# Two-layer network: mLSTM, then sliding-window attention, with AdaLN and gated FFN

A Trainium2 kernel in Tile, and a series of changes to it. Each change is traced through the code, then its result is given.

Activations for 768 tokens in two sequences are worked on in SBUF, and the projections split each fp32 operand into a `hi` and a `lo` part so that three PE matmuls per chunk form a product. Layer 0 runs `mlstm` and layer 1 runs `swa`; each is followed by an FFN whose up-projection is built from seven quarter products. Weights arrive by DMA mostly into `raw` tiles, ScalarE and VectorE split those of the projections into `whi` and `wlo`, and generators such as `adaln_v`, `adaln_g` and `project` are stepped between other products to fill idle engine time. Tiles of one tag share a fixed number of slots, while the FFN also keeps four fixed PSUM banks. The scheduler derives all semaphores from the traced order of reads and writes, and some blocks pin the order of named engines with `manual_schedule`.

## The inputs

The reference program's inputs, by name, type and shape:

~~~text
x_prompt: float32 [1, 256, 1024]
x_sample: float32 [1, 512, 1024]
c_prompt: float32 [1, 1024]
c_sample: float32 [1, 1024]
adaln_w: float32 [2, 1024, 6144]
adaln_b: float32 [2, 6144]
norm_g: float32 [2, 2, 1024]
mlstm_w_in: float32 [1, 1024, 4112]
mlstm_b_gate: float32 [1, 16]
mlstm_head_g: float32 [1, 4, 256]
mlstm_w_out: float32 [1, 1024, 1024]
attn_w_in: float32 [1, 1024, 1536]
attn_sink: float32 [1, 16]
attn_w_out: float32 [1, 1024, 1024]
rel_bias: float32 [32, 16]
ffn_w_up: float32 [2, 1024, 5632]
ffn_conv_w: float32 [2, 3, 5632]
ffn_conv_b: float32 [2, 5632]
ffn_w_down: float32 [2, 2816, 1024]
final_g: float32 [1024]
~~~

## The kernel

This version passes the check below. Parts that the changes do not touch are left out, as marked.

~~~python
from contextlib import ExitStack, contextmanager
import numpy as np
import concourse.bacc as bacc
import concourse.bass as bass
import concourse.tile as tile
from concourse import mybir
from concourse.bass_utils import run_bass_kernel_spmd
F32 = mybir.dt.float32
R = mybir.dt.float32r
AF = mybir.ActivationFunctionType
ALU = mybir.AluOpType
P = 128
D = 1024
KC = D // P
T = 768
SEQS = ((256, 768), (0, 256))
SAMPLE, PROMPT = (256, 768, 0), (0, 256, 1)
RANGES = ((256, 512, 0), (512, 768, 0), PROMPT)
H = T // 2
HALVES = ((0, H, None), (H, T, None))
GAP = 4
TG = T + GAP
DEPTH = 2
FF = 2816
FC = FF // P
NPART = FC // 2
EPS = 1e-6
LAG = 3
GROUP = 3
AHEAD = 6
HELD = float("inf")
BIG = 1.0e30
WINDOW = 128
NG = 0
AB = NG + 32
CW = AB + 96
CB = CW + 264
HG = CB + 88
FG = HG + 8
SK = FG + 8
BG = SK + 16
CT = BG + 2
NCST = CT + 16
ID = 0
MF = ID + P
MB = MF + P
OH = MB + P
NKC = OH + 512
U_MIN = 0
U_MOUT = 16
U_AIN = 20
U_AOUT = 26
U_FFN = 30
N_UNITS = U_FFN + DEPTH * NPART * 3
PAIRED = (0, 4, 1, 5, 2, 6, 3, 7)
def col(t):
    return t + (GAP if t >= 256 else 0)
def pieces(c0, c1):
    return [(max(c0, s0), min(c1, s1), q) for q, (s0, s1) in enumerate(SEQS) if max(c0, s0) < min(c1, s1)]
class Norm:
    def __init__(self, net, xt, rng, apply, on_pe=2, last=False, adds=None):
        self.net, self.xt, self.rng, self.apply = net, xt, rng, apply
        self.adds = adds or net.nc.gpsimd
        self.n = rng[1] - rng[0]
        self.sums = []
        self.on_pe = on_pe
        self.last = last
    def x(self, c):
        return self.xt[c // 4][:, c % 4, self.rng[0] : self.rng[1]]
    def square(self, c):
        net = self.net
        sq = net.tmp([P, self.n])
        net.nc.scalar.activation(sq, self.x(c), AF.Square)
        self.sums.append(sq)
        if 2 <= len(self.sums) and self.count < KC - self.on_pe:
            acc = self.sums[0]
            self.adds.tensor_tensor(acc, acc, self.sums.pop(), ALU.add)
        self.count += 1
    count = 0
    def stages(self):
# ... lines 81 to 87 left out
        r = net.nt.tile([P, nb], F32, tag="nr", name=net.nm("nr"), bufs=3)
# ... lines 89 to 96 left out
        for b in range(nb):
            net.mm(pr[:, b * P : (b + 1) * P], r[:, b : b + 1].to_broadcast([P, P]), net.ident, True, True)
        yield from self.apply(self.x, pr, self.rng)
    def run(self):
        for c in range(KC):
            self.square(c)
        for _ in self.stages():
            pass
class Net:
    def __init__(self, tc, ctx, io):
        self.tc, self.nc, self.io = tc, tc.nc, io
        pool = lambda n, **k: ctx.enter_context(tc.tile_pool(name=n, bufs=1, **k))
        self.cp = pool("consts")
        self.hp = pool("acts")
        self.stg = pool("stage")
        self.big = pool("big")
        self.nt = pool("normtmp")
        self.psp = pool("psum", space=bass.MemoryType.PSUM)
        self.dp = pool("scratch", space=bass.MemoryType.DRAM)
        self.turn = 0
        self.n = 0
        self.fill = iter(())
        self.pend = []
        self.early = {}
    def start(self, rng, gen):
        self.pend.append([next(gen), rng, gen])
    def tick(self, us):
        for p in list(self.pend):
            if p[0] is not HELD:
                p[0] -= us
            if p[0] <= 0:
                p[0] = next(p[2], None)
                if p[0] is None:
                    self.pend.remove(p)
    def advance(self, rng, until=None):
        for p in list(self.pend):
            while p[1] == rng and p[0] != until:
                p[0] = next(p[2], None)
                if p[0] is None:
                    self.pend.remove(p)
                if until is None:
                    break
    def take(self, rng):
        (p,) = [p for p in self.pend if p[1] == rng]
        self.pend.remove(p)
        return p[2]
    def ready(self, rng):
        for p in list(self.pend):
            if p[1][0] < rng[1] and rng[0] < p[1][1]:
                for _ in p[2]:
                    pass
                self.pend.remove(p)
    def nm(self, s):
        self.n += 1
        return f"{s}_{self.n}"
    @contextmanager
    def banks(self, fixed):
        with self.tc.tile_pool(name="ps", bufs=1, space=bass.MemoryType.PSUM) as self.pb:
            self.bank = [self.pb.tile([P, 512], F32, name=self.nm("ps")) for _ in range(4)] if fixed else None
            yield
    def ps(self):
        if self.bank is None:
            return self.pb.tile([P, 512], F32, tag="ps", name=self.nm("ps"), bufs=4)
        self.turn += 1
        return self.bank[self.turn % 4]
    def pa(self):
        return self.psp.tile([P, 512], F32, tag="pa", name=self.nm("pa"), bufs=4)
    def slab(self, shape, dt=F32):
        return self.big.tile(shape, dt, tag="slab", name=self.nm("slab"), bufs=6)
    def tmp(self, shape, dt=F32):
        return self.nt.tile(shape, dt, tag="nt", name=self.nm("nt"), bufs=8)
    def cst(self, col, n=1):
        return self.cstt[:, col : col + n]
    def mm(self, out, lhsT, rhs, start, stop):
        self.nc.tensor.matmul(out, lhsT, rhs, start=start, stop=stop)
    def fp_copy_split(self, hi, lo, src, scale=None):
        nc = self.nc
        if scale is None:
            nc.scalar.copy(hi, src)
            return nc.vector.tensor_tensor(lo, src, hi.bitcast(F32), ALU.subtract)
        else:
            nc.scalar.activation(hi, src, AF.Copy, scale=scale)
            return nc.vector.scalar_tensor_tensor(lo, src, scale, hi.bitcast(F32), ALU.mult, ALU.subtract)
    def raw(self, src):
        t = self.stg.tile([P, 1024], F32, tag="raw", name=self.nm("raw"), bufs=5)
        self.nc.sync.dma_start(t, src)
        return t
    def load(self, u, h):
        return self.raw(self.io["w"][u, :, h * 1024 : (h + 1) * 1024])
    def split(self, src):
        hi = self.stg.tile([P, 1024], R, tag="whi", name=self.nm("whi"), bufs=3)
        lo = self.stg.tile([P, 1024], R, tag="wlo", name=self.nm("wlo"), bufs=3)
        self.fp_copy_split(hi, lo, src)
        return hi, lo
    def halves(self, u):
        for h in range(2):
            yield h, self.early.pop((u, h), None) or self.split(self.load(u, h))
    def prefetch(self, u):
        for h in range(2):
            self.early[u, h] = self.split(self.load(u, h))
    def step(self, gen, n=1):
        for _ in range(n):
            next(gen, None)
    def gemmT(self, w, q, act=None):
        for o in self.gemmT_steps(w, q, act):
            pass
        self.tick((5.2, 2.6)[q])
        return o
    def gemmT_steps(self, w, q, act=None):
        s0, s1 = SEQS[q]
        wh, wl = (t.rearrange("p (k m) -> p k m", k=KC) for t in w)
        ps = self.ps()
        o = ps[:, : s1 - s0]
        for k in range(KC):
            if act is None:
                ah, al = self.hh[:, k, s0:s1], self.hl[:, k, s0:s1]
            else:
                ah, al = act(k, s0, s1)
            self.mm(o, wh[:, k], ah, k == 0, False)
            self.mm(o, wh[:, k], al, False, False)
            self.mm(o, wl[:, k], ah, False, k == KC - 1)
            yield o
    def window(self, items):
# ... lines 220 to 251 left out
    def setup(self):
        nc, io, cp = self.nc, self.io, self.cp
        self.cstt = cp.tile([P, NCST], F32, name="cstt")
        nc.sync.dma_start(self.cstt, io["cst"])
        self.kct = cp.tile([P, 3 * P], F32, name="kct")
        nc.sync.dma_start(self.kct[:, :P], io["kc"][:, :P])
        self.ident = self.kct[:, ID : ID + P]
        self.ones = cp.tile([P, P], F32, name="ones")
        nc.vector.memset(self.ones, 1.0)
        self.inv = cp.tile([P, 2], F32, name="inv")
        nc.vector.memset(self.inv, 1.0 / D)
        self.mhalf = cp.tile([P, 8], F32, name="mhalf")
        nc.vector.memset(self.mhalf, -0.5)
        self.silc = cp.tile([P, KC, 32], F32, name="silc")
# ... lines 266 to 269 left out
        self.mod = [cp.tile([P, 48, 2], F32, name=f"mod{l}") for l in range(DEPTH)]
        self.gain = [[cp.tile([P, KC, 2], F32, name=f"gain{l}{i}") for i in range(2)] for l in range(DEPTH)]
        self.zh = self.hp.tile([P, 4, 4, H], R, name="zh")
        self.zl = self.hp.tile([P, 4, 4, H], R, name="zl")
        flat = lambda z: z.rearrange("p a b c -> p (a b c)").rearrange("p (k t) -> p k t", k=KC)
        self.hh, self.hl = flat(self.zh), flat(self.zl)
    def load_x(self, src, ranges=RANGES, xt=None):
        xt = xt or [self.slab([P, 4, T]) for _ in range(2)]
        for c0, c1, _ in ranges:
            for i in range(2):
                self.nc.sync.dma_start(xt[i][:, :, c0:c1], src[:, 4 * i : 4 * i + 4, c0:c1])
        return xt
    def save_x(self, xt, dst, rng):
        c0, c1, _ = rng
        for i in range(2):
            self.nc.sync.dma_start(dst[:, 4 * i : 4 * i + 4, c0:c1], xt[i][:, :, c0:c1])
    def adaln(self, l, th):
        nc = self.nc
        hold = None
        def fetch(i):
            nonlocal hold
            k, h = divmod(i, 2)
            c0 = th * 2048 + h * 1024
            src = self.io["adaln_w"][l, k * P : (k + 1) * P, c0 : c0 + 1024]
            if k < 2:
                return self.raw(src)
            z = (i - 4) % 3
            if z == 0:
                hold = self.slab([P, 3, 1024])
            nc.sync.dma_start(hold[:, z], src)
            return hold[:, z]
# ... lines 301 to 311 left out
        sb = self.stg.tile([P, 2, 256], F32, tag="raw", name=self.nm("sb"), bufs=5)
# ... lines 313 to 325 left out
        if th == 0:
            for s in range(2):
                nc.vector.scalar_tensor_tensor(
# ... lines 329 to 332 left out
                    ALU.add,
                    ALU.mult,
                )
        yield
    def adaln_g(self, l, grp):
        nc = self.nc
        fetch = lambda k: self.raw(
            self.io["adaln_w"][l, k * P : (k + 1) * P, grp * 1024 : (grp + 1) * 1024]
        )
        part = [fetch(0), fetch(1)]
        yield
        ps = self.ps()
        for k in range(0, KC, 2):
            with self.tc.manual_schedule(engines={mybir.EngineType.PE}):
                for z in (1, 0):
                    for g in range(4):
                        self.mm(
                            ps[32 * g : 32 * g + 32, :256], self.silc[:, k + z, :],
                            part[z][:, g * 256 : (g + 1) * 256], k + 1 - z == 0, k + 1 - z == KC - 1,
                        )
            if k < KC - 2:
                part = [fetch(k + 2), fetch(k + 3)]
                yield
                yield
        sb = self.stg.tile([P, 2, P], F32, tag="raw", name=self.nm("sb"), bufs=5)
        nc.vector.tensor_copy(sb[:, 0], ps[:, :P])
        nc.scalar.copy(sb[:, 1], ps[:, P : 2 * P])
        pt = self.ps()[:, : 2 * P]
        for b in range(2):
            nc.tensor.transpose(pt[:, b * P : (b + 1) * P], sb[:, b], self.ident)
        src = pt.rearrange("p (b g s) -> p g b s", b=2, g=4)
        dst = self.mod[l][:, grp * 8 : (grp + 1) * 8, :].rearrange("p (g b) s -> p g b s", g=4)
# ... lines 365 to 367 left out
        i = {1: 0, 4: 1}.get(grp)
        if i is not None:
            for s in range(2):
                nc.vector.scalar_tensor_tensor(
                    self.gain[l][i][:, :, s], self.mod[l][:, grp * 8 : (grp + 1) * 8, s], 1.0,
                    self.cst(NG + (2 * l + i) * 8, 8), ALU.add, ALU.mult,
                )
        yield
    def adaln_v(self, l, pool):
        nc = self.nc
        stt = nc.vector.scalar_tensor_tensor
        rows = [(grp, k) for grp in range(6) for k in range(KC)]
        fetch = lambda grp, k: self.raw(
            self.io["adaln_w"][l, k * P : (k + 1) * P, grp * 1024 : (grp + 1) * 1024]
        )
        raw = fetch(*rows[0])
        yield
        for grp, k in rows:
            if k == 0:
                acc = pool.tile([P, 2, 1024], F32, tag="ada", name=self.nm("ada"), bufs=1)
            row = raw
            if (grp, k) != rows[-1]:
                raw = fetch(*rows[grp * KC + k + 1])
            for s in range(2):
                w = self.silc[:, k, s : s + 1]
                if k == 0:
                    nc.vector.tensor_scalar(acc[:, s], row, w, None, ALU.mult)
                else:
                    stt(acc[:, s], row, w, acc[:, s], ALU.mult, ALU.add)
            if k < KC - 1:
                yield
                continue
            with self.tc.high_priority():
                ps = self.ps()
                for s in range(2):
                    for b in range(2):
                        r0 = 32 * (2 * s + b)
                        self.mm(ps[r0 : r0 + 32, :], self.ones[:, :32], acc[:, s, b * 512 : (b + 1) * 512], True, True)
            sb = self.stg.tile([P, 2, 256], F32, tag="raw", name=self.nm("sb"), bufs=5)
            sb = [sb[:, z] for z in range(2)]
            nc.vector.tensor_copy(sb[0], ps[:, :256])
            nc.scalar.copy(sb[1], ps[:, 256:])
            pt = self.ps()
            for t in range(4):
                nc.tensor.transpose(
                    pt[:, t * P : (t + 1) * P], sb[t // 2][:, (t % 2) * P : (t % 2 + 1) * P], self.ident
                )
            src = pt.rearrange("p (t g s) -> p g t s", t=4, g=4)[:, :, :, 0]
# ... lines 416 to 419 left out
            i = {1: 0, 4: 1}.get(grp)
            if i is not None:
                for s in range(2):
                    stt(
                        self.gain[l][i][:, :, s], self.mod[l][:, grp * 8 : (grp + 1) * 8, s], 1.0,
                        self.cst(NG + (2 * l + i) * 8, 8), ALU.add, ALU.mult,
                    )
            yield
    def modulated(self, l, i):
        nc = self.nc
        def apply(x, pr, rng):
            c0, c1, q = rng
            for c in range(KC):
                t = self.tmp([P, c1 - c0])
                sh = self.mod[l][:, 24 * i + c, q : q + 1]
                nc.vector.scalar_tensor_tensor(t, x(c), self.gain[l][i][:, c, q : q + 1], pr, ALU.mult, ALU.mult)
                hi, lo = self.hh[:, c, c0:c1], self.hl[:, c, c0:c1]
                nc.scalar.activation(hi, t, AF.Identity, bias=sh)
                nc.vector.scalar_tensor_tensor(lo, t, sh, hi.bitcast(F32), ALU.add, ALU.subtract)
            return ()
        return apply
    def scaled(self, x, pr, rng):
        for c in range(KC):
            self.nc.vector.tensor_tensor(x(c), x(c), pr, ALU.mult)
        return ()
    def modulate(self, xt, rng, l, i):
        c0, c1, q = rng
        for c in range(KC):
            x = xt[c // 4][:, c % 4, c0:c1]
            self.nc.vector.tensor_scalar(
                x, x, self.gain[l][i][:, c, q : q + 1], self.mod[l][:, 24 * i + c, q : q + 1], ALU.mult, ALU.add
            )
            self.fp_copy_split(self.hh[:, c, c0:c1], self.hl[:, c, c0:c1], x)
# ... lines 453 to 465 left out
    def resid(self, xt, o, l, gc, c, rng):
        c0, c1, q = rng
        x = xt[c // 4][:, c % 4, c0:c1]
        self.nc.vector.scalar_tensor_tensor(x, o, self.mod[l][:, gc + c, q : q + 1], x, ALU.mult, ALU.add)
    def out_proj(self, u0, act, xt, l, apply):
        def tiles():
            kept = []
# ... lines 473 to 484 left out
        for i, (z, c, w) in enumerate(tiles()):
# ... lines 486 to 494 left out
            if i % KC == KC - 1:
                self.start(HALVES[z], norms[z].stages())
    def product(self, o, w, act, c0, c1):
        wh, wl = (t.rearrange("p (k m) -> p k m", k=KC) for t in w)
        for k in range(KC):
            if act is None:
                ah, al = self.hh[:, k, c0:c1], self.hl[:, k, c0:c1]
            else:
                ah, al = act(k, c0, c1)
            self.mm(o, wh[:, k], ah, k == 0, False)
            self.mm(o, wh[:, k], al, False, False)
            self.mm(o, wl[:, k], ah, False, k == KC - 1)
    def mlstm(self, pool, gw, xt):
        nc, io = self.nc, self.io
        T6 = T // P
        G = 36
        A = self.slab([P, 4, T])
        B = self.slab([P, 4, T])
# ... lines 513 to 515 left out
        def gates(q, o):
            s0, s1 = SEQS[q]
            nc.scalar.activation(gi[:, s0:s1], o[0:G], AF.Identity, bias=self.cstt[0:G, BG : BG + 1])
            nc.scalar.activation(gf[:, s0:s1], o[64 : 64 + G], AF.Identity, bias=self.cstt[0:G, BG + 1 : BG + 2])
        def keep(t, i, c):
            def evac(q, o):
                s0, s1 = SEQS[q]
                self.fp_copy_split(t[:, 0, c, s0:s1], t[:, 1, c, s0:s1], o, (1.0 / 16.0, None)[i])
            return evac
# ... lines 525 to 549 left out
        md = self.dp.tile([G, T], F32, name="mrows")
        nc.sync.dma_start(md, M)
        aT = pool.tile([P, T6, G], F32, name="aT")
        eT = pool.tile([P, T6, G], F32, name="eT")
        def columns(src, dst):
            pt = self.pa()[:, : T6 * G]
            for t in range(T6):
                nc.tensor.transpose(pt[:, t * G : (t + 1) * G], src[:, t * P : (t + 1) * P], self.ident[0:G, 0:G])
            nc.vector.tensor_copy(dst, pt.rearrange("p (t g) -> p t g", g=G))
        hsT = [self.slab([P, 4, T]) for _ in range(2)]
        for h in range(4):
# ... lines 561 to 590 left out
                def evac(t, o):
                    self.fp_copy_split(v[:, 0, t, :256], v[:, 1, t, :256], o)
                    if t % 2 == 0:
                        self.step(self.fill)
                    elif h:
                        self.step(self.fillp)
# ... lines 597 to 602 left out
            for q, (s0, s1) in enumerate(SEQS):
                n = (s1 - s0) // P
                for j in range(n):
                    kj = s0 // P + j
                    ks = slice(kj * P, (kj + 1) * P)
                    S = self.pa()[:, : s1 - s0]
# ... lines 609 to 614 left out
                    E = pool.tile([P, 640], F32, tag="E", name=self.nm("E"), bufs=2)
# ... lines 616 to 622 left out
                    if j < n - 1:
                        act(E[:, nb + P : w], mb[:, 0, (kj + 1) * P : s1], AF.Exp, bias=af, scale=-1.0)
                    nc.vector.tensor_tensor(E[:, :nb], S[:, :nb], E[:, :nb], ALU.mult)
                    nc.vector.tensor_tensor(E[:, nb:w], S[:, j * P :], E[:, nb:w], ALU.mult)
                    if q == 0:
                        t = [pool.tile([P, 640], R, tag="PT", name=self.nm("PT"), bufs=8) for _ in range(2)]
                        self.fp_copy_split(t[0][:, :w], t[1][:, :w], E[:, :w])
                        pts[q, j, 0] = [x[:, nb:w] for x in t]
                        pts[q, j, 1] = [x[:, :nb] for x in t]
                    else:
                        for d, cols in ((0, slice(nb, w)), (1, slice(0, nb))):
                            m = cols.stop - cols.start
                            pts[q, j, d] = [self.tmp([P, m], R) for _ in range(2)]
                            self.fp_copy_split(*pts[q, j, d], E[:, cols])
            if h:
                v = values()
            if h == 0:
                nc.vector.tensor_tensor(F, F, M, ALU.add)
                nc.scalar.activation(F, F, AF.Exp, scale=-1.0)
                columns(F, eT)
            self.prefetch(U_MIN + (3 * h + 3, 12)[h == 3])
            ss = pool.tile([P, T6], F32, tag="ss", name=self.nm("ss"), bufs=2)
            for q, (s0, s1) in enumerate(SEQS):
                n = (s1 - s0) // P
                self.step(self.fillp, 2)
                hq = []
                for i in range(n):
                    ti = s0 // P + i
                    hs = pool.tile([P, 256], F32, tag="hs", name=self.nm("hs"), bufs=4)
                    hq.append(hs)
                    dn = pool.tile([P, 2], F32, tag="dn", name=self.nm("dn"), bufs=4)
                    out = []
                    for d in range(2):
                        o = self.pa()[:, :258]
                        js = range(0, i + 1) if d == 0 else range(i, n)
                        for j in js:
                            ph, pl = pts[q, j, d]
                            c0 = (i - j) * P if d == 0 else i * P
                            tj = s0 // P + j
                            self.mm(o, ph[:, c0 : c0 + P], v[:, 0, tj], j == js[0], False)
# ... lines 663 to 671 left out
                    sq = pool.tile([P, 256], F32, tag="sq", name=self.nm("sq"), bufs=1)
# ... lines 673 to 690 left out
        for u in range(4):
            for c, w in self.halves(U_MIN + 12 + u):
                ch = 2 * u + c
                for q, (s0, s1) in enumerate(SEQS):
                    o = self.gemmT(w, q)
                    self.step(self.fill)
                    sg = pool.tile([P, s1 - s0], F32, tag="E", name=self.nm("sg"), bufs=2)
# ... lines 698 to 701 left out
    def swa(self, pool):
        nc, io = self.nc, self.io
        oh = pool.tile([33, 512], F32, tag="t", name="oh", bufs=4)
        nc.sync.dma_start(oh, io["kc"][0:33, OH : OH + 512])
        rb = pool.tile([33, 16], F32, name="rb")
        nc.vector.memset(rb[32:33], 1.0)
        nc.sync.dma_start(rb[0:32], io["rel_bias"])
        def halves2(o, hh, ll, p0):
            src = o[p0 : p0 + 64]
            for b in (p0, 64 - p0):
                nc.scalar.copy(hh[b : b + 64], src)
            for b in (p0, 64 - p0):
                nc.vector.tensor_tensor(ll[b : b + 64], src, hh[p0 : p0 + 64].bitcast(F32), ALU.subtract)
        kk = [self.slab([P, 2, 2, T], R) for _ in range(2)]
        def keys(c):
            def evac(q, o):
                s0, s1 = SEQS[q]
                for e in range(2):
                    halves2(o, kk[c][:, e, 0, s0:s1], kk[c][:, e, 1, s0:s1], 64 * e)
            return evac
# ... lines 722 to 726 left out
            def evac(q, o):
                s0, s1 = SEQS[q]
                for e in range(2):
                    src = o[64 * e : 64 * e + 64]
                    hi = qt[64 * e : 64 * e + 64, 2 * c + e, s0:s1]
                    lo = qt[64 - 64 * e : 128 - 64 * e, 2 * c + e, s0:s1]
                    nc.scalar.activation(hi, src, AF.Copy, scale=0.125)
                    nc.vector.scalar_tensor_tensor(lo, src, 0.125, hi.bitcast(F32), ALU.mult, ALU.subtract)
# ... lines 735 to 741 left out
        bs = pool.tile([16, 512], F32, tag="t", name="bs", bufs=4)
        nc.scalar.copy(bs, pb)
        bd = self.dp.tile([16, 512], F32, name="brow")
        nc.sync.dma_start(bd, bs)
        v = pool.tile([P, T // P, 256], F32, name="vn")
        self.gemmN(U_AIN + 1, lambda t, o: nc.scalar.copy(v[:, t], o))
        att = [self.slab([P, 4, T]) for _ in range(2)]
        def weights():
            yield next(rest)[1]
            for u in range(1, 4):
                for _, w in self.halves(U_AIN + 2 + u):
                    yield w
        def project():
            ws = weights()
            nxt = next(ws)
            for j in range(1, 8):
                w, nxt = nxt, next(ws, None)
                evac = queries(j // 2, j % 2)
                for q in range(2):
                    for o in self.gemmT_steps(w, q):
                        yield
                    evac(q, o)
        def pack(c):
            for s0, s1 in SEQS:
                self.fp_copy_split(self.hh[:, c, s0:s1], self.hl[:, c, s0:s1], att[c // 4][:, c % 4, s0:s1])
# ... lines 767 to 781 left out
        def scores(b):
            j, kv = b.j, b.j // 2
            if j not in bias:
                bias[j] = []
                for e in range(2):
                    bt = pool.tile([P, 384], F32, tag="bt", name=self.nm("bt"), bufs=3)
# ... lines 788 to 795 left out
            K = b.K
            b.t = t = pool.tile([P, 2, 384], F32, tag="t", name=self.nm("t"), bufs=4)
            st = pool.tile([P, 8], F32, tag="st", name=self.nm("st"), bufs=6)
            rm, mx, sm, rd = (st[:, 2 * z : 2 * z + 2] for z in range(4))
            for e in range(2):
                S = self.pa()[:, :K]
# ... lines 802 to 821 left out
        def flip(b):
            b.pt = pool.tile([P, 2, 384], F32, tag="pt", name=self.nm("pt"), bufs=5)
            for e in range(2):
# ... lines 825 to 830 left out
                else:
                    nc.scalar.copy(b.pt[:, e, : b.K], pp)
        def values(b):
            j, kv = b.j, b.j // 2
            if b.i == 0:
                po[j, b.q] = self.ps()
            o = po[j, b.q]
            for kb in range(b.nk):
# ... lines 839 to 846 left out
            if b.i == b.n - 1:
                nc.scalar.copy(att[j // 4][:, j % 4, b.s0 : b.s1], o[:, : b.s1 - b.s0])
        fill = project()
        nb = len(blocks)
        packed = done = 0
        with self.tc.manual_schedule(engines={mybir.EngineType.PE}):
            for x in range(nb + LAG + 1):
                while done < min(113, AHEAD + (x + 1) * (113 - AHEAD) // 40):
                    next(fill, None)
                    done += 1
                if x < nb:
                    scores(blocks[x])
                if LAG <= x < nb + LAG:
                    flip(blocks[x - LAG])
                if x > LAG and (x - LAG) % GROUP == 0:
                    for b in blocks[x - LAG - GROUP : x - LAG]:
                        values(b)
                    if x >= 36 and b.i == b.n - 1 and b.q == 1:
                        while packed <= b.j:
                            pack(packed)
                            packed += 1
        return None
    B11, B21, T2, T3, T1, T4, B22 = range(7)
    def quarter(self, i):
        y = lambda z: z.rearrange("p j k t -> p (j k) t")
        if i < 2:
            return [[y(z)[:, 4 * i + k] for k in range(4)] for z in (self.yh, self.yl)]
        if i < 6:
            return [[y(z)[:, 4 * i - 8 + k] for k in range(4)] for z in (self.zh, self.zl)]
        return self.b22
    def combined(self, l, i, pool):
        nc = self.nc
        one = lambda dt: pool.tile([P, H], dt, tag="bq", name=self.nm("bq"), bufs=8)
        full = {}
        def put(j, k, src):
            hi, lo = self.quarter(j)
            return self.fp_copy_split(hi[k], lo[k], src)
        def modulate(b, c, x, pr, rng):
            c0, c1, _ = rng
            for p0, p1, q in pieces(c0, c1):
                s = slice(p0 - c0, p1 - c0)
                sh = self.mod[l][:, 24 * i + c, q : q + 1]
                nc.vector.scalar_tensor_tensor(
                    b[:, s], x(c)[:, s], self.gain[l][i][:, c, q : q + 1], pr[:, s], ALU.mult, ALU.mult
                )
                nc.scalar.activation(b[:, s], b[:, s], AF.Identity, bias=sh)
        def apply(x, pr, rng):
# ... lines 894 to 903 left out
            dsh = pool.tile([P, 4], F32, name="dsh")
# ... lines 905 to 907 left out
            def scale(c):
                stt(held[:, c], x(c), self.gain[l][i][:, c, q : q + 1], pr, ALU.mult, ALU.mult)
            late = []
            def put_late(j, k, src):
                hi, lo = self.quarter(j)
                nc.scalar.copy(hi[k], src)
                flush()
                late.append((lo[k], src, hi[k].bitcast(F32)))
            def flush():
                while late:
                    nc.vector.tensor_tensor(*late.pop(), ALU.subtract)
# ... lines 919 to 928 left out
            for k in range(4):
                stt(full[k], held[:, 4 + k], sh(4 + k), full[k], ALU.add, ALU.subtract)
                put_late(self.T2, k, full[k])
                yield HELD
# ... lines 933 to 937 left out
            for k in range(4):
                hi, lo = self.b22[0][k], self.b22[1][k]
                nc.scalar.activation(hi, held[:, 4 + k], AF.Identity, bias=sh(4 + k))
                flush()
                stt(lo, held[:, 4 + k], sh(4 + k), hi.bitcast(F32), ALU.add, ALU.subtract)
            yield HELD
            for k in range(4):
                stt(held[:, k], held[:, 4 + k], dsh[:, k : k + 1], held[:, k], ALU.add, ALU.subtract)
                put_late(self.T3, k, held[:, k])
                yield HELD
            flush()
            yield HELD
        return apply
    def quarters(self, o, w, j, start, low=None):
        hi, lo = self.quarter(j)
        wh, wl = (t.rearrange("p (k m) -> p k m", k=4) for t in w)
        mm = self.nc.tensor.matmul
        for k in range(4):
            mm(o, wh[:, k], hi[k], start=start and k == 0, stop=False, skip_group_check=True)
            mm(o, wh[:, k], lo[k], start=False, stop=False, skip_group_check=True)
            if not low:
                mm(o, wl[:, k], hi[k], start=False, stop=k == 3, skip_group_check=True)
        if low:
            low()
            for k in range(4):
                mm(o, wl[:, k], hi[k], start=False, stop=k == 3, skip_group_check=True)
        self.tick(2.1)
    def evict(self, r, o):
        for p0, p1, _ in pieces(0, H):
            self.nc.scalar.copy(r[:, col(p0) : col(p0) + p1 - p0], o[:, p0:p1])
    def outset(self, o, w, r1):
        part = lambda i: [t[:, 512 * i : 512 * (i + 1)] for t in w]
        self.quarters(o, part(0), self.B11, True)
        self.nc.scalar.copy(r1[:, col(H) :], o)
        yield
        self.quarters(o, part(1), self.B21, False)
        self.evict(r1, o)
    def pair(self, pool, u, bank, rows, rest=False, behind=None):
        nc = self.nc
        r1, r2 = rows
        rb, ra = (self.load(u, h) for h in (1, 0))
        q = [t[:, 512 * i : 512 * (i + 1)] for t in (ra, rb) for i in range(2)]
        tt = nc.gpsimd.tensor_tensor
        tt(q[2], q[2], q[3], ALU.add)
        if not rest:
            wa = self.split(ra)
        tt(q[0], q[2], q[0], ALU.subtract)
        tt(q[1], q[1], q[0], ALU.subtract)
        s1h, s1l = (pool.tile([P, 512], R, tag=t, name=self.nm(t), bufs=1) for t in ("s1h", "s1l"))
        part = lambda w, i: [t[:, 512 * i : 512 * (i + 1)] for t in w]
        fork = r1[:, col(H) :]
        if not rest:
            fork = a = bank(0)
            self.quarters(a, part(wa, 0), self.B11, True)
        self.fp_copy_split(s1h, s1l, q[2])
        tt(q[2], q[3], q[0], ALU.subtract)
        wc = self.split(ra)
        wb = self.split(rb)
        e, b = bank(1), bank(2)
        nc.scalar.copy(b, fork)
        p5 = self.tmp([P, H])
        def fifth():
            self.quarters(e, (s1h, s1l), self.T1, True)
            nc.scalar.copy(p5, e)
        if not rest:
            fifth()
        self.quarters(b, part(wc, 0), self.T2, False)
        d = bank(3)
        fork = nc.scalar.copy(d, b)
        if behind:
            with self.tc.issue_after(fork.ins):
                behind()
        if rest:
            fifth()
        else:
            self.quarters(a, part(wa, 1), self.B21, False)
            self.evict(r1, a)
        self.quarters(d, part(wb, 0), self.T3, False)
        u3 = self.tmp([P, H])
        nc.scalar.copy(u3, d)
        self.quarters(b, part(wc, 1), self.B22, False)
        nc.vector.tensor_tensor(r1[:, col(H) :], b, p5, ALU.add)
        nc.vector.tensor_tensor(r2[:, col(H) :], e, u3, ALU.add)
        self.quarters(d, part(wb, 1), self.T4, False)
        self.evict(r2, d)
    def prepare(self, u0, l):
        flat = [z.rearrange("p j k t -> p (j k t)") for z in (self.zh, self.zl)]
        place = lambda j: [z[:, j : j + 1024] for z in flat]
        ahead = [place(12 * H), place(4 * H)]
        wa = place(0)
        spare = None
        if l:
            spare = self.slab([P, 3072], R)
            wa = [spare[:, 1024 * (z + 1) : 1024 * (z + 2)] for z in range(2)]
        self.fp_copy_split(*wa, self.load(u0 + 1, 0))
# ... lines 1033 to 1035 left out
    def head(self, u0, last_tile, pool, urows, mark, early):
# ... lines 1037 to 1041 left out
        s1 = [
            [pool.tile([P, 512], R, tag=t, name=self.nm(t), bufs=1) for t in ("s1h", "s1l")],
# ... lines 1044 to 1056 left out
        def sums(i):
            tt = nc.vector.tensor_tensor
            s2, s4, s1_, a22 = q[i]
            tt(s1_, s1_, a22, ALU.add)
            nc.scalar.copy(s1[i][0], s1_)
            tt(s2, s1_, s2, ALU.subtract)
            tt(s4, s4, s2, ALU.subtract)
            tt(s1[i][1], s1_, s1[i][0].bitcast(F32), ALU.subtract)
            tt(s1_, a22, s2, ALU.subtract)
        def split(src, to=None):
            hi, lo = to or (self.stg.tile([P, 1024], R, tag=t, name=self.nm(t), bufs=3) for t in ("whi", "wlo"))
            nc.scalar.copy(hi, src)
            return (hi, lo), lambda: nc.vector.tensor_tensor(lo, src, hi.bitcast(F32), ALU.subtract)
# ... lines 1070 to 1115 left out
        step(2)
        nc.scalar.copy(p5[1], banks[1][0])
        wb[0], low = split(rb[0])
        (e, b, d), (e2, b2, d2) = banks
        (r1, r2), (r3, r4) = rows
        second_half = lambda r: r[:, col(H) :]
        self.quarters(b, part(wc[0], 0), self.T2, False)
        step(2)
        nc.scalar.copy(d, b)
        step()
        self.quarters(b2, part(wc[1], 0), self.T2, False)
        step()
        nc.scalar.copy(d2, b2)
        low()
        self.quarters(b, part(wc[0], 1), self.B22, False)
        step(2)
        wb[1], low = split(rb[1])
        step(3)
        self.quarters(b2, part(wc[1], 1), self.B22, False)
        self.quarters(d, part(wb[0], 0), self.T3, False)
        act = nc.scalar.copy(u3[0], d)
        self.quarters(d2, part(wb[1], 0), self.T3, False, low)
        dve = tt(second_half(r1), b, p5[0], ALU.add)
        nc.scalar.copy(u3[1], d2)
        tt(second_half(r2), e, u3[0], ALU.add)
        tt(second_half(r3), b2, p5[1], ALU.add)
        self.quarters(d, part(wb[0], 1), self.T4, False)
        self.evict(r2, d)
        tt(second_half(r4), e2, u3[1], ALU.add)
        self.quarters(d2, part(wb[1], 1), self.T4, False)
        self.evict(r4, d2)
        return act.ins, dve.ins
    def ffn(self, l, xt, pool, last_tile, apply, keep=None):
        nc = self.nc
        u0 = U_FFN + l * NPART * 3
        early = self.prepare(u0, l)
        next(last_tile)
        urows = [self.slab([P, 4, TG]) for _ in range(2)]
        for urow in urows:
            nc.gpsimd.memset(urow[:, :, 256 : 256 + GAP], 0.0)
        behind = []
        def conv(u, y, ch):
            cb = self.cst(CB + l * 44 + ch)
            w = lambda tap: self.cst(CW + (l * 44 + ch) * 3 + tap)
            nc.scalar.activation(y, u, AF.Identity, bias=cb, scale=w(1))
            stt = nc.vector.scalar_tensor_tensor
            stt(y[:, 1:], u[:, :-1], w(0), y[:, 1:], ALU.mult, ALU.add)
            stt(y[:, :-1], u[:, 1:], w(2), y[:, :-1], ALU.mult, ALU.add)
        held = []
        def silu(yrow):
            for j in range(2):
                nc.scalar.activation(yrow[:, j], yrow[:, j], AF.Silu)
        def product(yrow, g):
            for j in range(2):
                y = yrow[:, 2 + j]
                nc.gpsimd.tensor_tensor(y, y, yrow[:, j], ALU.mult)
                self.fp_copy_split(g[:, 0, j], g[:, 1, j], y)
        def up(p):
            urow = urows[0] if p == 0 else urows[1]
            fixed = lambda i: self.bank[i][:, :H]
            if p == 0:
                eng = mybir.EngineType
                self.ready(HALVES[0])
                with self.tc.manual_schedule(engines={eng.PE, eng.Activation, eng.DVE}):
                    behind[:] = self.head(u0, last_tile, pool, urows, mark, early)
            yrow = self.slab([P, 4, TG])
            g = self.slab([P, 2, 2, TG], R)
            for i in range(2):
                if p:
                    rows = [urow[:, 2 * i + j] for j in range(2)]
                    with ExitStack() as order:
                        for ins in behind[2 * i :] if p == 1 else ():
                            order.enter_context(self.tc.issue_after(ins))
                        other = p == i == 1
                        bank = lambda j: self.pa()[:, :H] if j == 1 and other else fixed(j)
                        self.pair(pool, u0 + 3 * p + i, bank, rows, p == 1, held.pop() if held else None)
                for j in range(2):
                    conv(urow[:, 2 * i + j], yrow[:, 2 * i + j], i * FC + 2 * p + j)
                if i == 0:
                    held.append(lambda: silu(yrow))
            if p:
                product(yrow, g)
            else:
                gate = held.pop()
                held.append(lambda: (gate(), product(yrow, g)))
            return g
        def mark(t):
            hi, _ = self.quarter(self.B11)
            self.mm(t, hi[0][:, :P], hi[0], True, True)
        def down(p, g):
            ws = (w for _, w in self.halves(u0 + 3 * p + 2))
            chunk = lambda w, i: [t[:, 512 * i : 512 * (i + 1)] for t in w]
            def tile(w, c, rng):
                s0, s1, _ = rng
                o = self.pa()[:, : s1 - s0]
                cs = slice(c % 4 * P, (c % 4 + 1) * P)
                for i in range(2):
                    wh, wl = chunk(w, i)
                    gh, gl = (g[:, z, i, col(s0) : col(s0) + s1 - s0] for z in range(2))
                    self.mm(o, wh[:, cs], gh, i == 0, False)
                    self.mm(o, wh[:, cs], gl, False, False)
                    self.mm(o, wl[:, cs], gh, False, i == 1)
                self.resid(xt, o, l, 40, c, rng)
            if p < NPART - 1:
# ... lines 1220 to 1242 left out
    def run(self):
        tc = self.tc
        self.setup()
        with self.banks(False), tc.tile_pool(name="mlstm", bufs=1) as pool:
            act = self.first(pool)
        xs = self.dp.tile([P, KC, T], F32, name="xs")
        for l in range(DEPTH):
            if l == 1:
                with self.banks(False), tc.tile_pool(name="swa", bufs=1) as pool:
                    act = self.swa(pool)
            with self.banks(True), tc.tile_pool(name="ffn", bufs=1) as pool:
                self.yh = pool.tile([P, 2, 4, H], R, name="yh")
                self.yl = pool.tile([P, 2, 4, H], R, name="yl")
# ... lines 1256 to 1277 left out
        def chain(*gens):
            for g in gens:
                yield from g
# ... lines 1281 to 1286 left out
def _colpack(a):
    a = a.reshape(a.shape[:-1] + (-1, P))
    return np.moveaxis(a, -1, 0).reshape(P, -1)
def _unit_T(w):
    return w.reshape(KC, P, 2, P).transpose(1, 2, 0, 3).reshape(P, 2048)
def _unit_N(w):
    return w.reshape(KC, P, 256).transpose(1, 0, 2).reshape(P, 2048)
def _unit_D(w):
    return w.reshape(2, P, 2, 512).transpose(1, 2, 0, 3).reshape(P, 2048)
def _buckets():
    out = np.zeros(511, np.int64)
    edges = [8, 12, 16, 23, 32, 46, 64, 91]
    for i in range(511):
        rel = i - 255
        n = abs(rel)
        b = n if n < 8 else 7 + sum(n >= e for e in edges)
        out[i] = b + (16 if rel > 0 else 0)
    return out
# ... lines 1305 to 1368 left out
def build(arr):
    from contextlib import ExitStack
    nc = bacc.Bacc("TRN2", target_bir_lowering=False, num_devices=1, dynamic_dma_scratch_size=1024)
    io = {
        n: nc.dram_tensor(f"in_{n}_dram", a.shape, mybir.dt.from_np(a.dtype), kind="ExternalInput").ap()
        for n, a in arr.items()
    }
    io["y"] = nc.dram_tensor("out_0_dram", (P, KC, T), F32, kind="ExternalOutput").ap()
# ... lines 1377 to 1379 left out
def kernel(**inputs):
    arr = _pack({n: np.asarray(a) for n, a in inputs.items()})
    nc = build(arr)
    r = run_bass_kernel_spmd(nc, [{f"in_{n}_dram": a for n, a in arr.items()}], core_ids=[0])
    y = r.results[0]["out_0_dram"].transpose(1, 0, 2).reshape(D, T).T
    return (
        np.ascontiguousarray(y[0:256]).reshape(1, 256, D),
        np.ascontiguousarray(y[256:768]).reshape(1, 512, D),
    )
~~~

## The check

Each version is built for the chip and then run in the instruction-level simulator with its race detector on. The run must end, and the outputs must be finite and agree with the reference within bounds. A version can fail by a data race (a PSUM bank conflict among them), a semaphore race, a deadlock, NaN or inf, wrong values, a read of memory that it has not written, or a refusal by the build. The simulator fills memory that was never written with NaN and refuses most reads of bytes that still belong to an earlier tile. Tile gives a tile its slot at its first write; tiles of one tag take their slots in the order in which the code first writes them, while other ready work may be reordered; a deadlock over slots is found when the kernel is built.

## Change 1, to the kernel above

~~~diff
--- before.py
+++ after.py
@@ -640,7 +640,6 @@
                 nc.vector.tensor_tensor(F, F, M, ALU.add)
                 nc.scalar.activation(F, F, AF.Exp, scale=-1.0)
                 columns(F, eT)
-            self.prefetch(U_MIN + (3 * h + 3, 12)[h == 3])
             ss = pool.tile([P, T6], F32, tag="ss", name=self.nm("ss"), bufs=2)
             for q, (s0, s1) in enumerate(SEQS):
                 n = (s1 - s0) // P
~~~

The change removes the `self.prefetch` call in `mlstm`, so `halves` loads and splits each of these units when it reaches it. Two things are to be checked: whether `halves` yields the right `hi` and `lo` for every unit once `self.early` lacks these entries, and whether the `raw`, `whi` and `wlo` tiles, first written in their new order among the `self.fill` steps, always obtain slots.

`halves` evaluates `self.early.pop((u, h), None) or self.split(self.load(u, h))`. Without an entry, `pop` returns `None` and the right side runs. `prefetch` stored that same expression for units 3, 6, 9 and 12, with `h` running 0 then 1 on both paths. The same 1024 columns of `io["w"]` therefore reach the same `hi` and `lo`.

A `raw` tile that `halves` loads has two readers, the `hi` copy and the `lo` subtraction in `split`, both traced right behind its DMA. Around it, `adaln_v` carries one row across a `yield` and `adaln_g` two, so with one load four of five slots are pending.

`halves` is a generator, so the second half is split only after the loop body has used the first. For unit 12 that body is two `gemmT` calls, 2 × 8 × 3 = 48 matmuls. One pair of `whi` and `wlo` is pending out of three slots. Every wait for these tags points at readers traced earlier, so no circle can close.

Verdict: it passes the check.

Result: the version passed the check.

## Change 2, to the kernel above

~~~diff
--- before.py
+++ after.py
@@ -397,12 +397,11 @@
             if k < KC - 1:
                 yield
                 continue
-            with self.tc.high_priority():
-                ps = self.ps()
-                for s in range(2):
-                    for b in range(2):
-                        r0 = 32 * (2 * s + b)
-                        self.mm(ps[r0 : r0 + 32, :], self.ones[:, :32], acc[:, s, b * 512 : (b + 1) * 512], True, True)
+            ps = self.ps()
+            for s in range(2):
+                for b in range(2):
+                    r0 = 32 * (2 * s + b)
+                    self.mm(ps[r0 : r0 + 32, :], self.ones[:, :32], acc[:, s, b * 512 : (b + 1) * 512], True, True)
             sb = self.stg.tile([P, 2, 256], F32, tag="raw", name=self.nm("sb"), bufs=5)
             sb = [sb[:, z] for z in range(2)]
             nc.vector.tensor_copy(sb[0], ps[:, :256])
@@ -1134,8 +1133,9 @@
         self.quarters(b2, part(wc[1], 1), self.B22, False)
         self.quarters(d, part(wb[0], 0), self.T3, False)
         act = nc.scalar.copy(u3[0], d)
-        self.quarters(d2, part(wb[1], 0), self.T3, False, low)
+        low()
         dve = tt(second_half(r1), b, p5[0], ALU.add)
+        self.quarters(d2, part(wb[1], 0), self.T3, False)
         nc.scalar.copy(u3[1], d2)
         tt(second_half(r2), e, u3[0], ALU.add)
         tt(second_half(r3), b2, p5[1], ALU.add)
~~~

The change drops `high_priority` around the `self.ones` matmuls in `adaln_v`, and in `head` issues `low()` and the `dve` add before an undivided `quarters` call into `d2`. Two things are to be checked: whether `ps` and the single-slot `acc` are still written, read and released without a circular wait, and whether `low()` completes the `lo` of `wb[1]` before the `d2` matmuls read it.

`high_priority` states a scheduling preference and carries no dependency. `acc` has one slot of tag `ada`: sixteen DVE instructions fill it per group, and four matmuls with `self.ones[:, :32]` read it, traced before the next group's first write. They write 32 rows of `ps` each, from rows 0, 32, 64 and 96. By the Trainium skill's page "PSUM — Partial Sum Buffer", a starting matmul clears written-bits only in the quadrants it writes, so their mutual order is free. The two copies into `sb` then release `ps`. Each wait for `ada`, `ps` or `raw` points at readers traced earlier, and no circle forms.

In `head`, `split(rb[1])` issues the `hi` copy and returns `low`, the DVE subtraction that writes `lo`. `low()` is now traced once, before all twelve matmuls into `d2`; with `low` unset, `quarters` issues the `wl` matmuls inside its `k` loop. In pinned DVE order, `low()` needs an earlier ScalarE copy, and the `dve` add needs `b`, whose B22 matmuls stand earlier on the PE. `lo` is complete before it is read.

Verdict: it passes the check.

Result: the version passed the check.

## Change 3, to the kernel above

~~~diff
--- before.py
+++ after.py
@@ -1178,26 +1178,24 @@
                 self.ready(HALVES[0])
                 with self.tc.manual_schedule(engines={eng.PE, eng.Activation, eng.DVE}):
                     behind[:] = self.head(u0, last_tile, pool, urows, mark, early)
-            yrow = self.slab([P, 4, TG])
-            g = self.slab([P, 2, 2, TG], R)
             for i in range(2):
                 if p:
                     rows = [urow[:, 2 * i + j] for j in range(2)]
                     with ExitStack() as order:
                         for ins in behind[2 * i :] if p == 1 else ():
                             order.enter_context(self.tc.issue_after(ins))
-                        other = p == i == 1
-                        bank = lambda j: self.pa()[:, :H] if j == 1 and other else fixed(j)
-                        self.pair(pool, u0 + 3 * p + i, bank, rows, p == 1, held.pop() if held else None)
+                        self.pair(pool, u0 + 3 * p + i, fixed, rows, rest=p == 1)
+                if i == 0:
+                    yrow = self.slab([P, 4, TG])
+                    g = self.slab([P, 2, 2, TG], R)
                 for j in range(2):
-                    conv(urow[:, 2 * i + j], yrow[:, 2 * i + j], i * FC + 2 * p + j)
-                if i == 0:
-                    held.append(lambda: silu(yrow))
-            if p:
-                product(yrow, g)
-            else:
-                gate = held.pop()
-                held.append(lambda: (gate(), product(yrow, g)))
+                    y = yrow[:, 2 * i + j]
+                    conv(urow[:, 2 * i + j], y, i * FC + 2 * p + j)
+                    if i == 0:
+                        nc.scalar.activation(y, y, AF.Silu)
+                    else:
+                        nc.gpsimd.tensor_tensor(y, y, yrow[:, j], ALU.mult)
+                        self.fp_copy_split(g[:, 0, j], g[:, 1, j], y)
             return g
         def mark(t):
             hi, _ = self.quarter(self.B11)
~~~

The change runs the Silu and gate product inline in `up`, allocates `yrow` and `g` after the first `pair`, and gives every `pair` the `fixed` banks. Two things are to be checked: whether `yrow` and `g` obtain `slab` slots at their later first writes without a circular wait, and whether each `fixed` bank's earlier contents are fully read before the second `pair` at `p == 1` overwrites them.

A slot is given at the first write, not at `self.slab(...)`. `yrow` is first written by the activation in `conv` at `i == 0`, and `g` by `fp_copy_split` at `i == 1`. At `p == 0` the tag holds two tiles of `xt`, two `urows`, `yrow` and `g`: six of six. A `spare` slab serves `head`, traced earlier. From `p == 1` on `urows[0]` is no longer used, which leaves three slots for `yrow`, `g` and the previous `g`. All readers of `yrow` stand inside the same `up(p)`, so each wait points backward.

With `rest` true, `pair` uses `bank(1)`, `bank(2)` and `bank(3)`. The first pair's last readers are the add of `e` and `u3`, the add of `b` and `p5`, and `self.evict(r2, d)`. The second pair's first writes, `fifth()` into `e`, `nc.scalar.copy(b, fork)` and the copy into `d`, are traced after these readers on the same tiles. The scheduler makes each write wait for them, and `fifth()` opens with start set, so no old sum survives.

Verdict: it passes the check.

Result: the version passed the check.

## Change 4, on top of change 3

~~~diff
--- before.py
+++ after.py
@@ -117,7 +117,6 @@
         self.n = 0
         self.fill = iter(())
         self.pend = []
-        self.early = {}
     def start(self, rng, gen):
         self.pend.append([next(gen), rng, gen])
     def tick(self, us):
@@ -190,10 +189,7 @@
         return hi, lo
     def halves(self, u):
         for h in range(2):
-            yield h, self.early.pop((u, h), None) or self.split(self.load(u, h))
-    def prefetch(self, u):
-        for h in range(2):
-            self.early[u, h] = self.split(self.load(u, h))
+            yield h, self.split(self.load(u, h))
     def step(self, gen, n=1):
         for _ in range(n):
             next(gen, None)
@@ -339,20 +335,19 @@
         fetch = lambda k: self.raw(
             self.io["adaln_w"][l, k * P : (k + 1) * P, grp * 1024 : (grp + 1) * 1024]
         )
-        part = [fetch(0), fetch(1)]
+        part = fetch(0)
         yield
         ps = self.ps()
-        for k in range(0, KC, 2):
-            with self.tc.manual_schedule(engines={mybir.EngineType.PE}):
-                for z in (1, 0):
-                    for g in range(4):
-                        self.mm(
-                            ps[32 * g : 32 * g + 32, :256], self.silc[:, k + z, :],
-                            part[z][:, g * 256 : (g + 1) * 256], k + 1 - z == 0, k + 1 - z == KC - 1,
-                        )
-            if k < KC - 2:
-                part = [fetch(k + 2), fetch(k + 3)]
-                yield
+        for k in range(KC):
+            cur = part
+            if k < KC - 1:
+                part = fetch(k + 1)
+            for g in range(4):
+                r0 = 32 * g
+                self.mm(
+                    ps[r0 : r0 + 32, :256], self.silc[:, k, :], cur[:, g * 256 : (g + 1) * 256], k == 0, k == KC - 1
+                )
+            if k < KC - 1:
                 yield
         sb = self.stg.tile([P, 2, P], F32, tag="raw", name=self.nm("sb"), bufs=5)
         nc.vector.tensor_copy(sb[:, 0], ps[:, :P])
@@ -397,12 +392,11 @@
             if k < KC - 1:
                 yield
                 continue
-            with self.tc.high_priority():
-                ps = self.ps()
-                for s in range(2):
-                    for b in range(2):
-                        r0 = 32 * (2 * s + b)
-                        self.mm(ps[r0 : r0 + 32, :], self.ones[:, :32], acc[:, s, b * 512 : (b + 1) * 512], True, True)
+            ps = self.ps()
+            for s in range(2):
+                for b in range(2):
+                    r0 = 32 * (2 * s + b)
+                    self.mm(ps[r0 : r0 + 32, :], self.ones[:, :32], acc[:, s, b * 512 : (b + 1) * 512], True, True)
             sb = self.stg.tile([P, 2, 256], F32, tag="raw", name=self.nm("sb"), bufs=5)
             sb = [sb[:, z] for z in range(2)]
             nc.vector.tensor_copy(sb[0], ps[:, :256])
@@ -640,7 +634,6 @@
                 nc.vector.tensor_tensor(F, F, M, ALU.add)
                 nc.scalar.activation(F, F, AF.Exp, scale=-1.0)
                 columns(F, eT)
-            self.prefetch(U_MIN + (3 * h + 3, 12)[h == 3])
             ss = pool.tile([P, T6], F32, tag="ss", name=self.nm("ss"), bufs=2)
             for q, (s0, s1) in enumerate(SEQS):
                 n = (s1 - s0) // P
@@ -851,7 +844,7 @@
         packed = done = 0
         with self.tc.manual_schedule(engines={mybir.EngineType.PE}):
             for x in range(nb + LAG + 1):
-                while done < min(113, AHEAD + (x + 1) * (113 - AHEAD) // 40):
+                while done < min(112, AHEAD + (x + 1) * (112 - AHEAD) // 40):
                     next(fill, None)
                     done += 1
                 if x < nb:
@@ -865,6 +858,8 @@
                         while packed <= b.j:
                             pack(packed)
                             packed += 1
+        for _ in fill:
+            pass
         return None
     B11, B21, T2, T3, T1, T4, B22 = range(7)
     def quarter(self, i):
@@ -948,19 +943,14 @@
             flush()
             yield HELD
         return apply
-    def quarters(self, o, w, j, start, low=None):
+    def quarters(self, o, w, j, start):
         hi, lo = self.quarter(j)
         wh, wl = (t.rearrange("p (k m) -> p k m", k=4) for t in w)
         mm = self.nc.tensor.matmul
         for k in range(4):
             mm(o, wh[:, k], hi[k], start=start and k == 0, stop=False, skip_group_check=True)
             mm(o, wh[:, k], lo[k], start=False, stop=False, skip_group_check=True)
-            if not low:
-                mm(o, wl[:, k], hi[k], start=False, stop=k == 3, skip_group_check=True)
-        if low:
-            low()
-            for k in range(4):
-                mm(o, wl[:, k], hi[k], start=False, stop=k == 3, skip_group_check=True)
+            mm(o, wl[:, k], hi[k], start=False, stop=k == 3, skip_group_check=True)
         self.tick(2.1)
     def evict(self, r, o):
         for p0, p1, _ in pieces(0, H):
@@ -972,7 +962,7 @@
         yield
         self.quarters(o, part(1), self.B21, False)
         self.evict(r1, o)
-    def pair(self, pool, u, bank, rows, rest=False, behind=None):
+    def pair(self, pool, u, bank, rows, rest=False):
         nc = self.nc
         r1, r2 = rows
         rb, ra = (self.load(u, h) for h in (1, 0))
@@ -1003,10 +993,7 @@
             fifth()
         self.quarters(b, part(wc, 0), self.T2, False)
         d = bank(3)
-        fork = nc.scalar.copy(d, b)
-        if behind:
-            with self.tc.issue_after(fork.ins):
-                behind()
+        nc.scalar.copy(d, b)
         if rest:
             fifth()
         else:
@@ -1134,8 +1121,9 @@
         self.quarters(b2, part(wc[1], 1), self.B22, False)
         self.quarters(d, part(wb[0], 0), self.T3, False)
         act = nc.scalar.copy(u3[0], d)
-        self.quarters(d2, part(wb[1], 0), self.T3, False, low)
+        low()
         dve = tt(second_half(r1), b, p5[0], ALU.add)
+        self.quarters(d2, part(wb[1], 0), self.T3, False)
         nc.scalar.copy(u3[1], d2)
         tt(second_half(r2), e, u3[0], ALU.add)
         tt(second_half(r3), b2, p5[1], ALU.add)
@@ -1161,15 +1149,6 @@
             stt = nc.vector.scalar_tensor_tensor
             stt(y[:, 1:], u[:, :-1], w(0), y[:, 1:], ALU.mult, ALU.add)
             stt(y[:, :-1], u[:, 1:], w(2), y[:, :-1], ALU.mult, ALU.add)
-        held = []
-        def silu(yrow):
-            for j in range(2):
-                nc.scalar.activation(yrow[:, j], yrow[:, j], AF.Silu)
-        def product(yrow, g):
-            for j in range(2):
-                y = yrow[:, 2 + j]
-                nc.gpsimd.tensor_tensor(y, y, yrow[:, j], ALU.mult)
-                self.fp_copy_split(g[:, 0, j], g[:, 1, j], y)
         def up(p):
             urow = urows[0] if p == 0 else urows[1]
             fixed = lambda i: self.bank[i][:, :H]
~~~

The change removes prefetching, the `low` and `behind` hooks and `high_priority`, makes `adaln_g` fetch single rows, and paces `project` to 112 steps with a drain after the loop. Two things are to be checked: whether `adaln_g`, with its new yields, finishes `mod` and `gain` before their readers, and whether the last `evac(q, o)` of `project` writes `qt` before any `scores` block reads those columns.

`adaln_g` now yields once before its loop, once after each of rows 0 to 6, and once at the end. The copies, transposes and writes of `mod` and `gain` stand between the matmuls with `k == KC - 1` and the closing `yield`. They run on the ninth resume where the eighth did it before, in the same internal order. What decides is the other place.

`project` runs `j` from 1 to 7 and two `q`, and `gemmT_steps` yields `KC` = 8 times: 7 × 2 × 8 = 112 yields. `evac(q, o)` stands behind the eighth yield, so it runs on the following `next`. For `j` = 7, `q` = 1 that is the 113th. The loop caps `done` at 112, reached at `x` = 39 with 6 + 40 × 106 // 40.

The last `evac` therefore runs in `for _ in fill:`, after every `scores(blocks[x])` has been traced. Columns 0 to 256 of `qt` at `2 * c + e`, `c` = 1, are read before their write, with no dependency to hold the read. Those bytes still belong to an earlier tile of the slot.

Verdict: it reads memory that it has not written, or goes out of bounds.

Result: the version read memory that it had not written, or went out of bounds.

~~~text
RuntimeError: Attempt to read data for sbuf tensor slab_1590_11663 (id: 1085) accessed memory that's potentially conflicting with
  - slab_1319_9893 (line 164, 
~~~
